# Final RMS norm and output stage of the two-layer RetNet/HGRN2/conv-FFN kernel: how the weighted residual is held before it is transposed out

A Trainium2 kernel in Tile, reviewed for correctness before it was run.

## The reference

~~~python
import math
import jax, jax.numpy as jnp
from jax import lax
import numpy as np
D_MODEL = 1024
BATCH = 1
SEQ = 1024
DEPTH = 2
HEAD_DIM = 128
RET_HEADS = D_MODEL // (2 * HEAD_DIM)
RET_DK = HEAD_DIM
RET_DV = HEAD_DIM
HGRN_HEADS = D_MODEL // (2 * HEAD_DIM)
HGRN_DK = HEAD_DIM
HGRN_DV = HEAD_DIM
RET_WIDTH = RET_HEADS * RET_DV
HGRN_WIDTH = HGRN_HEADS * HGRN_DV
MIX_WIDTH = RET_WIDTH + HGRN_WIDTH
RET_QK_W = RET_HEADS * RET_DK
HGRN_QK_W = HGRN_HEADS * HGRN_DK
SPLIT_SIZES = (RET_QK_W, RET_QK_W, RET_WIDTH, RET_WIDTH,
               HGRN_QK_W, HGRN_QK_W, HGRN_WIDTH, HGRN_WIDTH)
IN_COLS = sum(SPLIT_SIZES)
D_FF = 2816
CONV_WIDTH = 3
CHUNK = 64
ROPE_BASE = 10000.0
EPS = 1e-6
N_MOD = 6
kernel_name = 'hymba_style_retnet_hgrn2_convffn_adaln'
def rms_norm(x, w):
    xf = x.astype(jnp.float32)
    y = xf * lax.rsqrt(jnp.mean(xf * xf, axis=-1, keepdims=True) + EPS)
    return (y * w.astype(jnp.float32)).astype(x.dtype)
def head_norm(o, w):
    H, D = o.shape[-2], o.shape[-1]
    y = o * lax.rsqrt(jnp.mean(o * o, axis=-1, keepdims=True) + EPS)
    return y * w.astype(jnp.float32).reshape(H, D)
def rotary(x, cos, sin):
    x1, x2 = jnp.split(x, 2, axis=-1)
    c = cos[None, :, None, :]
    s = sin[None, :, None, :]
    return jnp.concatenate([x1 * c - x2 * s, x1 * s + x2 * c], axis=-1)
def to_chunks(t):
    B, S, H, D = t.shape
    n = S // CHUNK
    return t.astype(jnp.float32).reshape(B, n, CHUNK, H, D).transpose(1, 0, 3, 2, 4)
def from_chunks(t):
    n, B, H, C, D = t.shape
    return t.transpose(1, 0, 3, 2, 4).reshape(B, n * C, H, D)
def retention_chunkwise(q, k, v, log_gamma):
    qc, kc, vc = to_chunks(q), to_chunks(k), to_chunks(v)
    B, H, DK, DV = qc.shape[1], qc.shape[2], qc.shape[4], vc.shape[4]
    pos = jnp.arange(CHUNK, dtype=jnp.float32)
    lg = log_gamma.astype(jnp.float32)[:, None]
    rel = pos[:, None] - pos[None, :]
    decay_mask = jnp.where(rel[None] >= 0, jnp.exp(lg[:, :, None] * jnp.maximum(rel, 0.0)[None]), 0.0)
    q_decay = jnp.exp(lg * (pos + 1.0))[None, :, :, None]
    k_decay = jnp.exp(lg * (CHUNK - 1.0 - pos))[None, :, :, None]
    chunk_decay = jnp.exp(lg[:, 0] * CHUNK)[None, :, None, None]
    def step(state, inp):
        qi, ki, vi = inp
        scores = jnp.einsum('bhid,bhjd->bhij', qi, ki) * decay_mask[None]
        intra = jnp.einsum('bhij,bhjv->bhiv', scores, vi)
        inter = jnp.einsum('bhid,bhdv->bhiv', qi, state) * q_decay
        new_state = state * chunk_decay + jnp.einsum('bhjd,bhjv->bhdv', ki * k_decay, vi)
        return new_state, intra + inter
    init = jnp.zeros((B, H, DK, DV), jnp.float32)
    _, out = lax.scan(step, init, (qc, kc, vc))
    return from_chunks(out)
def hgrn2_chunkwise(q, log_f, k, v):
    qc, lfc, kc, vc = to_chunks(q), to_chunks(log_f), to_chunks(k), to_chunks(v)
    B, H, DK, DV = qc.shape[1], qc.shape[2], qc.shape[4], vc.shape[4]
    causal = jnp.tril(jnp.ones((CHUNK, CHUNK), dtype=bool))[:, :, None]
    def step(state, inp):
        qi, lfi, ki, vi = inp
        b = jnp.cumsum(lfi, axis=-2)
        diff = b[:, :, :, None, :] - b[:, :, None, :, :]
        decay = jnp.where(causal, jnp.exp(jnp.where(causal, diff, 0.0)), 0.0)
        scores = jnp.sum(qi[:, :, :, None, :] * ki[:, :, None, :, :] * decay, axis=-1)
        intra = jnp.einsum('bhij,bhjv->bhiv', scores, vi)
        inter = jnp.einsum('bhid,bhdv->bhiv', qi * jnp.exp(b), state)
        b_last = b[:, :, -1:, :]
        new_state = state * jnp.exp(b_last)[:, :, 0, :, None] + jnp.einsum('bhjd,bhjv->bhdv', ki * jnp.exp(b_last - b), vi)
        return new_state, intra + inter
    init = jnp.zeros((B, H, DK, DV), jnp.float32)
    _, out = lax.scan(step, init, (qc, lfc, kc, vc))
    return from_chunks(out)
def hybrid_mixer(h, w_in, w_out, ret_norm_w, hgrn_norm_w, lb, cos, sin, log_gamma):
    B, S, _ = h.shape
    proj = h @ w_in
    idx = np.cumsum(SPLIT_SIZES)[:-1].tolist()
    rq, rk, rv, rg, hq, hf, hi, hg = jnp.split(proj, idx, axis=-1)
    rq = rotary(rq.reshape(B, S, RET_HEADS, RET_DK).astype(jnp.float32), cos, sin)
    rk = rotary(rk.reshape(B, S, RET_HEADS, RET_DK).astype(jnp.float32), cos, sin) * (RET_DK ** -0.5)
    rv = rv.reshape(B, S, RET_HEADS, RET_DV)
    r_out = retention_chunkwise(rq, rk, rv, log_gamma)
    r_out = head_norm(r_out, ret_norm_w) * jax.nn.silu(rg.astype(jnp.float32).reshape(B, S, RET_HEADS, RET_DV))
    z = hf.astype(jnp.float32).reshape(B, S, HGRN_HEADS, HGRN_DK)
    lbh = lb.astype(jnp.float32).reshape(HGRN_HEADS, HGRN_DK)
    log_f = jax.nn.log_sigmoid(z) + jnp.log1p(lbh * jnp.exp(-z))
    k_in = (1.0 - lbh) * jax.nn.sigmoid(-z)
    q_h = jax.nn.silu(hq.astype(jnp.float32).reshape(B, S, HGRN_HEADS, HGRN_DK))
    v_h = hi.reshape(B, S, HGRN_HEADS, HGRN_DV)
    g_out = hgrn2_chunkwise(q_h, log_f, k_in, v_h)
    g_out = head_norm(g_out, hgrn_norm_w) * jax.nn.silu(hg.astype(jnp.float32).reshape(B, S, HGRN_HEADS, HGRN_DV))
    merged = jnp.concatenate([r_out.reshape(B, S, RET_WIDTH), g_out.reshape(B, S, HGRN_WIDTH)], axis=-1)
    return merged.astype(h.dtype) @ w_out
def conv_ffn(h, w_gate, w_val, conv_w, conv_b, w_down):
    a = h @ w_gate
    S = a.shape[1]
    ap = jnp.pad(a, ((0, 0), (CONV_WIDTH - 1, 0), (0, 0)))
    acc = conv_b[None, None, :] + ap[:, 0:S] * conv_w[0]
    for j in range(1, CONV_WIDTH):
        acc = acc + ap[:, j:j + S] * conv_w[j]
    return (jax.nn.silu(acc) * (h @ w_val)) @ w_down
def setup_inputs(seed: int = 0) -> dict:
    key = jax.random.key(seed)
    ks = jax.random.split(key, 20)
    f32 = jnp.float32
    nrm = lambda k, shape, s: (jax.random.normal(k, shape, f32) * s).astype(f32)
    return {
        'x': nrm(ks[0], (BATCH, SEQ, D_MODEL), 1.0),
        'c': nrm(ks[1], (BATCH, D_MODEL), 1.0),
        'w_in': nrm(ks[2], (DEPTH, D_MODEL, IN_COLS), D_MODEL ** -0.5),
        'w_out': nrm(ks[3], (DEPTH, MIX_WIDTH, D_MODEL), MIX_WIDTH ** -0.5),
        'ret_norm_w': 1.0 + nrm(ks[4], (DEPTH, RET_WIDTH), 0.02),
        'hgrn_norm_w': 1.0 + nrm(ks[5], (DEPTH, HGRN_WIDTH), 0.02),
        'hgrn_lb_logits': nrm(ks[6], (DEPTH, HGRN_HEADS * HGRN_DK), 0.1),
        'norm1_w': 1.0 + nrm(ks[7], (DEPTH, D_MODEL), 0.02),
        'norm2_w': 1.0 + nrm(ks[8], (DEPTH, D_MODEL), 0.02),
        'ada_w': nrm(ks[9], (DEPTH, D_MODEL, N_MOD * D_MODEL), 0.5 * D_MODEL ** -0.5),
        'ada_b': nrm(ks[10], (DEPTH, N_MOD * D_MODEL), 0.01),
        'w_gate': nrm(ks[11], (DEPTH, D_MODEL, D_FF), D_MODEL ** -0.5),
        'w_val': nrm(ks[12], (DEPTH, D_MODEL, D_FF), D_MODEL ** -0.5),
        'conv_w': nrm(ks[13], (DEPTH, CONV_WIDTH, D_FF), CONV_WIDTH ** -0.5),
        'conv_b': nrm(ks[14], (DEPTH, D_FF), 0.01),
        'w_down': nrm(ks[15], (DEPTH, D_FF, D_MODEL), D_FF ** -0.5),
        'final_norm_w': 1.0 + nrm(ks[16], (D_MODEL,), 0.02),
    }
def reference(x, c, w_in, w_out, ret_norm_w, hgrn_norm_w, hgrn_lb_logits, norm1_w, norm2_w,
              ada_w, ada_b, w_gate, w_val, conv_w, conv_b, w_down, final_norm_w):
    S = x.shape[1]
    pos = jnp.arange(S, dtype=jnp.float32)
    inv_freq = ROPE_BASE ** (-jnp.arange(0, RET_DK, 2, dtype=jnp.float32) / RET_DK)
    ang = pos[:, None] * inv_freq[None, :]
    cos, sin = jnp.cos(ang), jnp.sin(ang)
    log_gamma = jnp.log(1.0 - jnp.exp2(-5.0 - jnp.arange(RET_HEADS, dtype=jnp.float32)))
    p = jax.nn.softmax(hgrn_lb_logits.astype(jnp.float32), axis=0)
    lower_bounds = jnp.cumsum(p, axis=0) - p[0:1]
    c_act = jax.nn.silu(c)
    for l in range(DEPTH):
        mod = (c_act @ ada_w[l] + ada_b[l])[:, None, :]
        sh1, sc1, g1, sh2, sc2, g2 = jnp.split(mod, N_MOD, axis=-1)
        h = rms_norm(x, norm1_w[l]) * (1.0 + sc1) + sh1
        x = x + g1 * hybrid_mixer(h, w_in[l], w_out[l], ret_norm_w[l], hgrn_norm_w[l],
                                  lower_bounds[l], cos, sin, log_gamma)
        h = rms_norm(x, norm2_w[l]) * (1.0 + sc2) + sh2
        x = x + g2 * conv_ffn(h, w_gate[l], w_val[l], conv_w[l], conv_b[l], w_down[l])
    return rms_norm(x, final_norm_w)
_drawn_inputs = setup_inputs
def setup_inputs(seed=0):
    import zlib
    import numpy as np
    out = dict(_drawn_inputs(seed))
    spreads = {}
    factors = {'ret_norm_w': 8.0,
     'hgrn_norm_w': 8.0,
     'hgrn_lb_logits': 8.0,
     'norm1_w': 5.877,
     'norm2_w': 6.495,
     'ada_b': 3.247,
     'conv_b': 34.894,
     'final_norm_w': 8.183}
    for name, (base, spread) in spreads.items():
        noise = np.random.default_rng([zlib.crc32(name.encode()), seed]).standard_normal(out[name].shape)
        drawn = base * np.exp(spread * noise) if base else spread * noise
        out[name] = __import__('jax').numpy.asarray(drawn.astype(out[name].dtype))
    for name, factor in factors.items():
        out[name] = (out[name] * factor).astype(out[name].dtype)
    return out
~~~

## The kernel before

This version gave wrong values:

~~~text
output 0 (1, 1024, 1024): relative error 1.031e+00 (under 2e-2 is asked for); farthest at (0, 82, 275): -5.226062297821045 for 65.80391693115234
~~~

~~~python
import math
from contextlib import ExitStack, contextmanager
import concourse.bass as bass
import concourse.tile as tile
from concourse import mybir
from concourse.masks import make_identity
from concourse._compat import with_exitstack
F32 = mybir.dt.float32
F32R = mybir.dt.float32r
I32 = mybir.dt.int32
U8 = mybir.dt.uint8
AF = mybir.ActivationFunctionType
ALU = mybir.AluOpType
P = 128
D = 1024
S = 1024
KT = D // P
DEPTH = 2
HEADS = 4
D_FF = 2816
FT = D_FF // P
C = 128
NCH = S // C
EPS = 1e-6
LEVELS = 7
HALF = 512
GROUPS = (4, 4, 4, 4, 3, 3)
NZ = 10
NA = 11
NACT = 5
HP = 4000
@with_exitstack
def kernel_body(
    ctx: ExitStack,
    tc: tile.TileContext,
    x_in, c_in, w_in, w_out, ret_norm_w, hgrn_norm_w, lb_logits, norm1_w, norm2_w,
    ada_w, ada_b, w_gate, w_val, conv_w, conv_b, w_down, final_w,
    cos_c, sin_c, dmask_c, dec_c, hmask_c, sel_c,
    out,
):
    nc = tc.nc
    V, A, G, T = nc.vector, nc.scalar, nc.gpsimd, nc.tensor
    gammas = [1.0 - 2.0 ** (-5 - h) for h in range(HEADS)]
    const = ctx.enter_context(tc.tile_pool(name="const", bufs=1))
    stg = ctx.enter_context(tc.tile_pool(name="stg", bufs=3))
    small = ctx.enter_context(tc.tile_pool(name="small", bufs=2))
    psum = ctx.enter_context(tc.tile_pool(name="psum", bufs=2, space=bass.MemoryType.PSUM))
    dram = ctx.enter_context(tc.tile_pool(name="dram", bufs=1, space=bass.MemoryType.DRAM))
    def hp():
        return tc.high_priority(offset=HP)
    zt = [const.tile([P, S], F32, name=f"z{i}") for i in range(NZ)]
    zfree = list(range(NZ))
    class Z:
        def __init__(self):
            self.i = zfree.pop(0)
            self.t = zt[self.i]
        def free(self):
            zfree.append(self.i)
    acts_free = []
    def open_mixer(l):
        st = ExitStack()
        pool = st.enter_context(tc.tile_pool(name=f"mix{l}", bufs=1, reuse_waits="tile"))
        for i in range(NA):
            zt.append(pool.tile([P, S], F32, name=f"m{l}_{i}"))
            zfree.append(len(zt) - 1)
        return st
    def close_mixer(st):
        assert all(i in zfree for i in range(len(zt) - NA, len(zt)))
        for i in range(len(zt) - NA, len(zt)):
            zfree.remove(i)
        st.close()
    def open_ffn(l):
        st = ExitStack()
        pool = st.enter_context(tc.tile_pool(name=f"ffn{l}", bufs=1, reuse_waits="tile"))
        acts_free[:] = [(pool.tile([P, S], F32R, name=f"ah{l}_{i}"), pool.tile([P, S], F32R, name=f"al{l}_{i}"))
                        for i in range(NACT)]
        return st
    def mm_ps(name):
        return psum.tile([P, S], F32, tag="mm", bufs=2, name=name)
    def at_ps(name):
        return psum.tile([P, HALF], F32, tag="at", bufs=4, name=name)
    ident = const.tile([P, P], F32, name="ident")
    make_identity(nc, ident)
    onec = const.tile([P, 1], F32, name="onec")
    V.memset(onec, 1.0)
    hhi = const.tile([P, 2, KT, HALF], F32R, name="hhi")
    hlo = const.tile([P, 2, KT, HALF], F32R, name="hlo")
    vec_a = [("c", c_in.rearrange("b (r p) -> (b r) p", p=P), 8)]
    vec_a += [("n1", norm1_w.rearrange("l (r p) -> (l r) p", p=P), 16),
              ("n2", norm2_w.rearrange("l (r p) -> (l r) p", p=P), 16),
              ("fw", final_w.rearrange("(r p) -> r p", p=P), 8),
              ("rw", ret_norm_w.rearrange("l (r p) -> (l r) p", p=P), 8),
              ("hw", hgrn_norm_w.rearrange("l (r p) -> (l r) p", p=P), 8),
              ("lg", lb_logits.rearrange("l (r p) -> (l r) p", p=P), 8),
              ("cb", conv_b.rearrange("l (r p) -> (l r) p", p=P), 44)]
    cw_rows = conv_w.rearrange("l j (r p) -> (l j r) p", p=P)
    vec_b = [("ab", ada_b.rearrange("l (r p) -> (l r) p", p=P), 96)]
    vec_c = [("cw0", cw_rows[0:66], 66)]
    vec_d = [("cw1", cw_rows[66:132], 66)]
    col = {}
    for gi, grp in enumerate((vec_a, vec_b, vec_c, vec_d)):
        z = Z()
        n = sum(g[2] for g in grp)
        r0 = 0
        cols = const.tile([P, n], F32, name=f"cols{gi}")
        for name, ap, k in grp:
            nc.scalar.dma_start(out=z.t[r0:r0 + k, 0:P], in_=ap)
            col[name] = (cols, r0)
            r0 += k
        ps = at_ps(f"vps{gi}")
        T.transpose(ps[:, 0:n], z.t[0:n, 0:P], ident[0:n, 0:n])
        V.tensor_copy(out=cols, in_=ps[:, 0:n])
        z.free()
    def cl(name, i, n=1):
        t, r0 = col[name]
        return t[:, r0 + i:r0 + i + n]
    cact = const.tile([P, KT], F32, name="cact")
    A.activation(cact, cl("c", 0, 8), AF.Silu)
    mod = const.tile([P, DEPTH * 48], F32, name="mod")
    def ada_block(l, b):
        acc = Z()
        a = acc.t[:, 0:HALF]
        for kp in range(4):
            raw = stg.tile([P, S], F32, tag="raw", bufs=3, name=f"aw{l}_{b}_{kp}")
            rv = raw[:, :].rearrange("p (a n) -> p a n", a=2)
            nc.sync.dma_start(
                out=rv,
                in_=ada_w[l, kp * 256:(kp + 1) * 256, b * HALF:(b + 1) * HALF].rearrange("(a p) n -> p a n", p=P))
            for j in range(2):
                k = kp * 2 + j
                if k == 0:
                    V.tensor_scalar_mul(a, rv[:, 0, :], cact[:, 0:1])
                else:
                    V.scalar_tensor_tensor(out=a, in0=rv[:, j, :], scalar=cact[:, k:k + 1], in1=a,
                                           op0=ALU.mult, op1=ALU.add)
        ps = at_ps(f"aps{l}_{b}")
        for j in range(4):
            T.matmul(ps[:, j:j + 1], a[:, j * P:(j + 1) * P], onec, start=True, stop=True)
        o = l * 48 + b * 4
        V.tensor_tensor(out=mod[:, o:o + 4], in0=ps[:, 0:4], in1=cl("ab", o, 4), op=ALU.add)
        acc.free()
    modA = const.tile([P, DEPTH * 16], F32, name="modA")
    def ada_scale(l, which):
        o = l * 48 + (8 if which == 0 else 32)
        d = l * 16 + which * 8
        w = cl("n1" if which == 0 else "n2", l * 8, 8)
        V.scalar_tensor_tensor(out=modA[:, d:d + 8], in0=mod[:, o:o + 8], scalar=1.0, in1=w,
                               op0=ALU.add, op1=ALU.mult)
    def load_x(half):
        nat = []
        for b in range(4):
            z = Z()
            nc.gpsimd.dma_start(out=z.t, in_=x_in[half * HALF + b * P: half * HALF + (b + 1) * P, :])
            nat.append(z)
        for d in range(KT):
            ps = at_ps(f"xps{half}_{d}")
            for b in range(4):
                T.transpose(ps[:, b * P:(b + 1) * P], nat[b].t[:, d * P:(d + 1) * P], ident)
            dst = xs[d].t[:, half * HALF:(half + 1) * HALF]
            if d % 2:
                V.tensor_copy(out=dst, in_=ps)
            else:
                A.activation(dst, ps, AF.Copy)
        for z in nat:
            z.free()
    def rsqrt_cols(v, y, w):
        V.tensor_scalar(out=y.bitcast(I32), in0=v.bitcast(I32), scalar1=-0.5, scalar2=1597463007.0,
                        op0=ALU.mult, op1=ALU.add)
        for _ in range(3):
            V.tensor_mul(w, y, y)
            V.scalar_tensor_tensor(out=w, in0=w, scalar=-0.5, in1=v, op0=ALU.mult, op1=ALU.mult)
            V.scalar_tensor_tensor(out=y, in0=w, scalar=1.5, in1=y, op0=ALU.add, op1=ALU.mult)
    def token_rstd(half, nm):
        sl = slice(half * HALF, (half + 1) * HALF)
        z = Z()
        z2 = Z()
        acc, sqs = z.t[:, 0:HALF], (z.t[:, HALF:S], z2.t[:, 0:HALF])
        for d in range(KT):
            if d == 0:
                A.activation(acc, xs[d].t[:, sl], AF.Square)
            else:
                sq = sqs[d % 2]
                A.activation(sq, xs[d].t[:, sl], AF.Square)
                V.tensor_add(acc, acc, sq)
        ps = at_ps(f"nps{nm}")
        for b in range(4):
            T.matmul(ps[:, b:b + 1], acc[:, b * P:(b + 1) * P], onec, start=True, stop=True)
        st = small.tile([P, 12], F32, tag="nst", name=f"nst{nm}")
        v, y, w = st[:, 0:4], st[:, 4:8], st[:, 8:12]
        V.tensor_scalar(out=v, in0=ps[:, 0:4], scalar1=1.0 / D, scalar2=EPS, op0=ALU.mult, op1=ALU.add)
        rsqrt_cols(v, y, w)
        z.free()
        z2.free()
        return y
    def norm(half, l, which):
        nm = f"{l}_{which}_{half}"
        sl = slice(half * HALF, (half + 1) * HALF)
        y = token_rstd(half, nm)
        ps = at_ps(f"rT{nm}")
        T.transpose(ps[0:4, 0:P], y, ident)
        rT = small.tile([4, P], F32, tag="rT", name=f"rTs{nm}")
        V.tensor_copy(out=rT, in_=ps[0:4, 0:P])
        rb = at_ps(f"rb{nm}")
        for b in range(4):
            T.matmul(rb[:, b * P:(b + 1) * P], sel[:, b, :], rT, start=True, stop=True)
        z = Z()
        for d in range(KT):
            t = z.t[:, (d % 2) * HALF:(d % 2 + 1) * HALF]
            V.scalar_tensor_tensor(out=t, in0=xs[d].t[:, sl], scalar=modA[:, l * 16 + which * 8 + d:][:, 0:1], in1=rb,
                                   op0=ALU.mult, op1=ALU.mult)
            sh = mod[:, l * 48 + which * 24 + d:][:, 0:1]
            A.activation(hhi[:, half, d, :], t, AF.Identity, bias=sh)
            V.scalar_tensor_tensor(out=hlo[:, half, d, :], in0=t, scalar=sh, in1=hhi[:, half, d, :],
                                   op0=ALU.add, op1=ALU.subtract)
        z.free()
    def stage(src, a, b, nm):
        raw = stg.tile([P, S], F32, tag="raw", bufs=3, name=f"raw{nm}")
        hi = stg.tile([P, S], F32R, tag="whi", name=f"whi{nm}")
        lo = stg.tile([P, S], F32R, tag="wlo", name=f"wlo{nm}")
        n = a * b
        with hp():
            nc.sync.dma_start(out=raw[:, 0:n].rearrange("p (a b) -> p a b", a=a), in_=src)
            A.activation(hi[:, 0:n], raw[:, 0:n], AF.Copy)
            V.tensor_tensor(out=lo[:, 0:n], in0=raw[:, 0:n], in1=hi[:, 0:n], op=ALU.subtract)
        return (hi[:, 0:n].rearrange("p (a b) -> p a b", a=a), lo[:, 0:n].rearrange("p (a b) -> p a b", a=a))
    def wcols(w, l, n0, nm):
        return stage(w[l, :, n0:n0 + P].rearrange("(k p) n -> p k n", p=P), KT, P, nm)
    def gemm_half(ps, wh, wl, half, order):
        last = len(order) - 1
        for i, k in enumerate(order):
            rh, rl = hhi[:, half, k, :], hlo[:, half, k, :]
            T.matmul(ps, wh[:, k, :], rh, start=i == 0, stop=False)
            T.matmul(ps, wh[:, k, :], rl, start=False, stop=False)
            T.matmul(ps, wl[:, k, :], rh, start=False, stop=i == last)
    def unit(w, l, n0, nm):
        wh, wl = wcols(w, l, n0, nm)
        ps = mm_ps(f"u{nm}")
        for half in range(2):
            gemm_half(ps[:, half * HALF:(half + 1) * HALF], wh, wl, half, range(KT))
        return ps
    def transpose8(src, nm, evac):
        dst = Z()
        for hb in range(2):
            ps = at_ps(f"tp{nm}_{hb}")
            for c in range(4):
                cc = hb * 4 + c
                T.transpose(ps[:, c * C:(c + 1) * C], src[:, cc * C:(cc + 1) * C], ident)
            evac(dst.t[:, hb * HALF:(hb + 1) * HALF], ps)
        return dst
    def copy_evac(o, i):
        A.activation(o, i, AF.Copy)
    def states(kn, vn, decay, nm):
        st = Z()
        for hb in range(2):
            n = 4 if hb == 0 else 3
            ps = at_ps(f"kv{nm}_{hb}")
            for c in range(n):
                cc = hb * 4 + c
                T.matmul(ps[:, c * C:(c + 1) * C], kn[:, cc * C:(cc + 1) * C], vn[:, cc * C:(cc + 1) * C],
                         start=True, stop=True)
            for c in range(n):
                cc = hb * 4 + c
                o = st.t[:, cc * C:(cc + 1) * C]
                if cc == 0:
                    V.tensor_copy(out=o, in_=ps[:, 0:C])
                else:
                    V.scalar_tensor_tensor(out=o, in0=st.t[:, (cc - 1) * C:cc * C], scalar=decay(cc),
                                           in1=ps[:, c * C:(c + 1) * C], op0=ALU.mult, op1=ALU.add)
        return st
    def outputs(sT, vn, q, st, odec, wcol, dst, nm):
        ops = []
        ss = small.tile([P, 32], F32, tag="hst", name=f"hst{nm}")
        jz = Z()
        for hb in range(2):
            ps = at_ps(f"o{nm}_{hb}")
            ops.append(ps)
            for c in range(4):
                cc = hb * 4 + c
                o = ps[:, c * C:(c + 1) * C]
                cs = slice(cc * C, (cc + 1) * C)
                T.matmul(o, sT[:, cs], vn[:, cs], start=True, stop=cc == 0)
                if cc:
                    T.matmul(o, q[:, cs], st[:, (cc - 1) * C:cc * C], start=False, stop=True)
            for c in range(4):
                cc = hb * 4 + c
                A.activation(jz.t[:, cc * C:(cc + 1) * C], ps[:, c * C:(c + 1) * C], AF.Square,
                             scale=1.0 if odec is None else odec, accum_out=ss[:, cc:cc + 1])
        v, y, w = ss[:, 8:16], ss[:, 16:24], ss[:, 24:32]
        V.tensor_scalar(out=v, in0=ss[:, 0:8], scalar1=1.0 / C, scalar2=EPS, op0=ALU.mult, op1=ALU.add)
        rsqrt_cols(v, y, w)
        if odec is not None:
            V.tensor_scalar_mul(y, y, odec)
        for hb in range(2):
            V.tensor_mul(jz.t[:, hb * HALF:(hb + 1) * HALF].rearrange("p (c t) -> p c t", c=4),
                         ops[hb][:, :].rearrange("p (c t) -> p c t", c=4),
                         y[:, hb * 4:hb * 4 + 4].unsqueeze(2).to_broadcast([P, 4, C]))
        for hb in range(2):
            ps = at_ps(f"ot{nm}_{hb}")
            for c in range(4):
                cc = hb * 4 + c
                T.transpose(ps[:, c * C:(c + 1) * C], jz.t[:, cc * C:(cc + 1) * C], ident)
            A.activation(dst.t[:, hb * HALF:(hb + 1) * HALF], ps, AF.Copy, scale=wcol)
        jz.free()
    def rotary(ps, nm):
        r, sw = Z(), Z()
        with hp():
            V.tensor_mul(r.t, ps, cosT)
            A.activation(sw.t[0:64, :], ps[64:128, :], AF.Copy)
            A.activation(sw.t[64:128, :], ps[0:64, :], AF.Copy)
        G.tensor_mul(sw.t, sw.t, sinS)
        V.tensor_add(r.t, r.t, sw.t)
        sw.free()
        return r
    def ret_head(l, h, dst):
        nm = f"r{l}_{h}"
        q = rotary(unit(w_in, l, h * P, nm + "q"), nm + "q")
        k = rotary(unit(w_in, l, 512 + h * P, nm + "k"), nm + "k")
        vps = unit(w_in, l, 1024 + h * P, nm + "v")
        vT = Z()
        with hp():
            A.activation(vT.t, vps, AF.Copy)
        kdec = dec[:, h:h + 1]
        kn = transpose8(k.t, nm + "k", lambda o, i: A.activation(o, i, AF.Copy, scale=kdec))
        vn = transpose8(vT.t, nm + "v", copy_evac)
        vT.free()
        sT = Z()
        for hb in range(2):
            ps = at_ps(f"s{nm}_{hb}")
            for c in range(4):
                cs = slice((hb * 4 + c) * C, (hb * 4 + c + 1) * C)
                T.matmul(ps[:, c * C:(c + 1) * C], k.t[:, cs], q.t[:, cs], start=True, stop=True)
            V.tensor_mul(sT.t[:, hb * HALF:(hb + 1) * HALF].rearrange("p (c t) -> p c t", c=4),
                         ps[:, :].rearrange("p (c t) -> p c t", c=4),
                         dmask[:, h:h + 1, :].to_broadcast([P, 4, C]))
        k.free()
        st = states(kn.t, vn.t, lambda c: float(gammas[h] ** C), nm)
        kn.free()
        outputs(sT.t, vn.t, q.t, st.t, dec[:, 4 + h:5 + h], cl("rw", l * 4 + h), dst, nm)
        for t in (sT, vn, q, st):
            t.free()
    def hgrn_head(l, h, dst):
        nm = f"h{l}_{h}"
        ol, lb = omlb[:, l * 4 + h:l * 4 + h + 1], lbc[:, l * 4 + h:l * 4 + h + 1]
        zps = unit(w_in, l, 2560 + h * P, nm + "f")
        f, k = Z(), Z()
        with hp():
            A.activation(f.t, zps, AF.Sigmoid)
            A.activation(k.t, zps, AF.Sigmoid, scale=-1.0)
        f1 = Z()
        mk = small.tile([P, S], U8, tag="mk", bufs=1, name=f"mk{nm}")
        V.tensor_scalar(out=mk, in0=f.t, scalar1=0.5, scalar2=None, op0=ALU.is_gt)
        V.tensor_scalar_mul(k.t, k.t, ol)
        V.tensor_scalar(out=f.t, in0=f.t, scalar1=ol, scalar2=lb, op0=ALU.mult, op1=ALU.add)
        V.tensor_scalar(out=f1.t, in0=k.t, scalar1=-1.0, scalar2=1.0, op0=ALU.mult, op1=ALU.add)
        V.copy_predicated(f.t, mk, f1.t)
        f1.free()
        qps = unit(w_in, l, 2048 + h * P, nm + "q")
        q = Z()
        with hp():
            A.activation(q.t, qps, AF.Silu)
        vps = unit(w_in, l, 3072 + h * P, nm + "v")
        vT = Z()
        with hp():
            A.activation(vT.t, vps, AF.Copy)
        qp = Z()
        V.tensor_mul(qp.t, q.t, f.t)
        tt = Z()
        tl = [f.t[:, :]]
        o = 0
        for i in range(LEVELS):
            n = S >> (i + 1)
            prev = tl[-1].rearrange("p (b t) -> p b t", t=2)
            cur = tt.t[:, o:o + n]
            V.tensor_mul(cur.unsqueeze(2), prev[:, :, 0:1], prev[:, :, 1:2])
            tl.append(cur)
            o += n
        vn = transpose8(vT.t, nm + "v", copy_evac)
        vT.free()
        sT = Z()
        for hb in range(2):
            ps = at_ps(f"d{nm}_{hb}")
            for c in range(4):
                cs = slice((hb * 4 + c) * C, (hb * 4 + c + 1) * C)
                T.matmul(ps[:, c * C:(c + 1) * C], k.t[:, cs], q.t[:, cs], start=True, stop=True)
            V.tensor_mul(sT.t[:, hb * HALF:(hb + 1) * HALF].rearrange("p (c t) -> p c t", c=4),
                         ps[:, :].rearrange("p (c t) -> p c t", c=4),
                         ident[:, :].unsqueeze(1).to_broadcast([P, 4, C]))
        q.free()
        for i in range(LEVELS):
            s = 1 << i
            ps = at_ps(f"l{nm}_{i}")
            for c in range(NCH):
                cs = slice(c * C, (c + 1) * C)
                T.matmul(ps[:, c * 64:(c + 1) * 64].rearrange("p (b t) -> p b t", t=s), k.t[:, cs],
                         qp.t[:, cs].rearrange("p (b t) -> p b t", t=s)[:, 1::2, :], start=True, stop=True)
            V.copy_predicated(sT.t[:, :].rearrange("p (b t) -> p b t", t=s)[:, 1::2, :],
                              hmask[:, i, :].rearrange("p (b t) -> p b t", t=s),
                              ps[:, :].rearrange("p (b t) -> p b t", t=s))
            nb = S // (2 * s)
            tv = tl[i].rearrange("p (b t) -> p b t", t=2)
            kv = k.t[:, :].rearrange("p (b t) -> p b t", t=s)[:, 0::2, :]
            qv = qp.t[:, :].rearrange("p (b t) -> p b t", t=s)[:, 1::2, :]
            V.tensor_mul(qv, qv, tv[:, :, 0:1].to_broadcast([P, nb, s]))
            V.tensor_mul(kv, kv, tv[:, :, 1:2].to_broadcast([P, nb, s]))
        f.free()
        kn = transpose8(k.t, nm + "k", copy_evac)
        k.free()
        tlast = tl[LEVELS]
        st = states(kn.t, vn.t, lambda c: tlast[:, c:c + 1], nm)
        kn.free()
        tt.free()
        outputs(sT.t, vn.t, qp.t, st.t, None, cl("hw", l * 4 + h), dst, nm)
        for t in (sT, vn, qp, st):
            t.free()
    mixer = open_mixer(0)
    xs = [Z() for _ in range(KT)]
    load_x(0)
    for b in (2, 0, 3, 1):
        ada_block(0, b)
    ada_scale(0, 0)
    load_x(1)
    sel = const.tile([4, 4, P], F32, name="sel")
    nc.scalar.dma_start(out=sel, in_=sel_c.rearrange("a (b p) -> a b p", b=4))
    cosT = const.tile([P, S], F32, name="cosT")
    sinS = const.tile([P, S], F32, name="sinS")
    dmask = const.tile([P, HEADS, C], F32, name="dmask")
    dec = const.tile([P, 8], F32, name="dec")
    hmask = const.tile([P, LEVELS, HALF], U8, name="hmask")
    nc.gpsimd.dma_start(out=cosT, in_=cos_c)
    nc.gpsimd.dma_start(out=sinS, in_=sin_c)
    nc.gpsimd.dma_start(out=dmask, in_=dmask_c.rearrange("p (h c) -> p h c", h=HEADS))
    nc.gpsimd.dma_start(out=dec, in_=dec_c)
    z = Z()
    nc.gpsimd.dma_start(out=z.t[:, 0:LEVELS * 64], in_=hmask_c)
    for i in range(LEVELS):
        V.tensor_copy(out=hmask[:, i, :].rearrange("p (c t) -> p c t", c=NCH),
                      in_=z.t[:, i * 64:(i + 1) * 64].unsqueeze(1).to_broadcast([P, NCH, 64]))
    z.free()
    lbc = const.tile([P, DEPTH * HEADS], F32, name="lbc")
    omlb = const.tile([P, DEPTH * HEADS], F32, name="omlb")
    ex = const.tile([P, DEPTH * HEADS], F32, name="ex")
    sm = const.tile([P, 8], F32, name="sm")
    V.tensor_tensor(out=sm[:, 0:4], in0=cl("lg", 0, 4), in1=cl("lg", 4, 4), op=ALU.max)
    for l in range(DEPTH):
        V.tensor_tensor(out=ex[:, l * 4:l * 4 + 4], in0=cl("lg", l * 4, 4), in1=sm[:, 0:4], op=ALU.subtract)
    A.activation(ex, ex, AF.Exp)
    V.tensor_add(sm[:, 0:4], ex[:, 0:4], ex[:, 4:8])
    V.reciprocal(sm[:, 4:8], sm[:, 0:4])
    for l in range(DEPTH):
        V.tensor_mul(ex[:, l * 4:l * 4 + 4], ex[:, l * 4:l * 4 + 4], sm[:, 4:8])
    V.tensor_copy(out=sm[:, 0:4], in_=ex[:, 0:4])
    for l in range(DEPTH):
        if l:
            V.tensor_add(sm[:, 0:4], sm[:, 0:4], ex[:, l * 4:l * 4 + 4])
        V.tensor_tensor(out=lbc[:, l * 4:l * 4 + 4], in0=sm[:, 0:4], in1=ex[:, 0:4], op=ALU.subtract)
    V.tensor_scalar(out=omlb, in0=lbc, scalar1=-1.0, scalar2=1.0, op0=ALU.mult, op1=ALU.add)
    norm(0, 0, 0)
    norm(1, 0, 0)
    for l in range(DEPTH):
        if l:
            mixer = open_mixer(l)
        spill = dram.tile([KT, P, S], F32, name=f"spill{l}")
        for d in range(KT):
            nc.gpsimd.dma_start(out=spill[d], in_=xs[d].t)
        for d in range(KT):
            xs[d].free()
        m = {}
        todo = [b for b in ((4, 5, 6, 7, 8, 9, 10, 11) if l == 0 else ())]
        for h in range(HEADS):
            m[4 + h] = Z()
            hgrn_head(l, h, m[4 + h])
            if todo:
                ada_block(l, todo.pop(0))
            m[h] = Z()
            ret_head(l, h, m[h])
            if todo:
                ada_block(l, todo.pop(0))
        if l == 0:
            ada_scale(l, 1)
        order = []
        for h in range(HEADS):
            order += [4 + h, h]
        for i in order:
            n0 = 1536 + i * P if i < 4 else 3584 + (i - 4) * P
            gps = unit(w_in, l, n0, f"g{l}_{i}")
            sg = Z()
            with hp():
                A.activation(sg.t, gps, AF.Silu)
            V.tensor_mul(m[i].t, m[i].t, sg.t)
            sg.free()
        for i in order:
            src = m[i].t[:, :].rearrange("p (h n) -> p h n", h=2)
            A.activation(hhi[:, :, i, :], src, AF.Copy)
            V.tensor_tensor(out=hlo[:, :, i, :], in0=src, in1=hhi[:, :, i, :], op=ALU.subtract)
            m[i].free()
        close_mixer(mixer)
        xs = [Z() for _ in range(KT)]
        for d in range(KT):
            nc.gpsimd.dma_start(out=xs[d].t, in_=spill[d])
        def resid(ps, d, sl, gate):
            with hp():
                V.scalar_tensor_tensor(out=xs[d].t[:, sl], in0=ps, scalar=mod[:, l * 48 + gate + d:][:, 0:1],
                                       in1=xs[d].t[:, sl], op0=ALU.mult, op1=ALU.add)
        for n in range(5):
            wh, wl = wcols(w_out, l, n * P, f"wo{l}_{n}")
            ps = mm_ps(f"wo{l}_{n}")
            for half in range(2):
                gemm_half(ps[:, half * HALF:(half + 1) * HALF], wh, wl, half, order)
            resid(ps, n, slice(0, S), 16)
        tail = {n: wcols(w_out, l, n * P, f"wo{l}_{n}") for n in range(5, KT)}
        for half in range(2):
            for n in range(5, KT):
                ps = at_ps(f"wo{l}_{n}_{half}")
                gemm_half(ps, *tail[n], half, order)
                resid(ps, n, slice(half * HALF, (half + 1) * HALF), 16)
            norm(half, l, 1)
        ffn = open_ffn(l)
        ada_todo = list(range(12)) if l + 1 < DEPTH else []
        def ffn_tile(ft, nm):
            gps = unit(w_gate, l, ft * P, nm + "g")
            tmp = Z()
            cw = [cl(f"cw{l}", j * FT + ft) for j in range(3)]
            with hp():
                A.activation(tmp.t, gps, AF.Identity, bias=cl("cb", l * FT + ft), scale=cw[2])
                V.scalar_tensor_tensor(out=tmp.t[:, 1:], in0=gps[:, 0:S - 1], scalar=cw[1], in1=tmp.t[:, 1:],
                                       op0=ALU.mult, op1=ALU.add)
                V.scalar_tensor_tensor(out=tmp.t[:, 2:], in0=gps[:, 0:S - 2], scalar=cw[0], in1=tmp.t[:, 2:],
                                       op0=ALU.mult, op1=ALU.add)
                A.activation(tmp.t, tmp.t, AF.Silu)
            vps = unit(w_val, l, ft * P, nm + "v")
            hi, lo = acts_free.pop(0)
            with hp():
                V.tensor_mul(tmp.t, vps, tmp.t)
                A.activation(hi, tmp.t, AF.Copy)
                V.tensor_tensor(out=lo, in0=tmp.t, in1=hi, op=ALU.subtract)
            tmp.free()
            return hi, lo
        def down_mm(ps, wh, wl, j, acts, half):
            sl = slice(half * HALF, (half + 1) * HALF)
            last = len(acts) - 1
            for i, (hi, lo) in enumerate(acts):
                a, b = wh[:, i, j * P:(j + 1) * P], wl[:, i, j * P:(j + 1) * P]
                rh, rl = hi[:, sl], lo[:, sl]
                T.matmul(ps, a, rh, start=i == 0, stop=False)
                T.matmul(ps, a, rl, start=False, stop=False)
                T.matmul(ps, b, rh, start=False, stop=i == last)
        def down_stage(f0, acts, dp, nm):
            k = len(acts)
            return stage(w_down[l, f0 * P:(f0 + k) * P, dp * 256:(dp + 1) * 256].rearrange("(k p) n -> p k n", p=P),
                         k, 256, nm)
        def down(f0, acts, nm):
            for dp in range(4):
                wh, wl = down_stage(f0, acts, dp, f"{nm}_{dp}")
                for j in range(2):
                    d = dp * 2 + j
                    ps = mm_ps(f"{nm}_{d}")
                    for half in range(2):
                        down_mm(ps[:, half * HALF:(half + 1) * HALF], wh, wl, j, acts, half)
                    resid(ps, d, slice(0, S), 40)
            acts_free.extend(acts)
        pend = None
        ft = 0
        for gi, k in enumerate(GROUPS):
            acts = []
            f0 = ft
            for j in range(k):
                acts.append(ffn_tile(ft, f"f{l}_{ft}"))
                ft += 1
                if ada_todo and ft % 2:
                    ada_block(l + 1, ada_todo.pop(0))
                if j == 0 and pend is not None:
                    down(*pend)
                    pend = None
            pend = (f0, acts, f"dn{l}_{gi}")
        while ada_todo:
            ada_block(l + 1, ada_todo.pop(0))
        if l + 1 < DEPTH:
            ada_scale(l + 1, 0)
            ada_scale(l + 1, 1)
        f0, acts, nm = pend
        for half in range(2):
            sl = slice(half * HALF, (half + 1) * HALF)
            for dp in range(4):
                wh, wl = down_stage(f0, acts, dp, f"{nm}_{dp}_{half}")
                for j in range(2):
                    d = dp * 2 + j
                    ps = at_ps(f"{nm}_{d}_{half}")
                    down_mm(ps, wh, wl, j, acts, half)
                    resid(ps, d, sl, 40)
            if l + 1 < DEPTH:
                norm(half, l + 1, 0)
            else:
                y = token_rstd(half, f"fin{half}")
                xw = []
                for d in range(0, KT, 2):
                    z = Z()
                    for j in range(2):
                        A.activation(z.t[:, j * HALF:(j + 1) * HALF], xs[d + j].t[:, sl], AF.Copy,
                                     scale=cl("fw", d + j))
                        xw.append(z.t[:, j * HALF:(j + 1) * HALF])
                    if j:
                        z.free()
                for b in range(4):
                    o = Z()
                    for hb in range(2):
                        ps = at_ps(f"fo{half}_{b}_{hb}")
                        for j in range(4):
                            T.transpose(ps[:, j * P:(j + 1) * P], xw[hb * 4 + j][:, b * P:(b + 1) * P], ident)
                        dst = o.t[:, hb * HALF:(hb + 1) * HALF]
                        if hb:
                            V.tensor_scalar_mul(dst, ps, y[:, b:b + 1])
                        else:
                            A.activation(dst, ps, AF.Copy, scale=y[:, b:b + 1])
                    nc.sync.dma_start(out=out[half * HALF + b * P: half * HALF + (b + 1) * P, :], in_=o.t)
                    o.free()
        ffn.close()
def _constants():
    import numpy as np
    f32 = np.float32
    pos = np.arange(S, dtype=f32)
    inv = (f32(10000.0) ** (-np.arange(0, P, 2, dtype=f32) / f32(P))).astype(f32)
    ang = (pos[:, None] * inv[None, :]).astype(f32)
    cos, sin = np.cos(ang).T.astype(f32), np.sin(ang).T.astype(f32)
    cos_t = np.concatenate([cos, cos], axis=0)
    sin_t = np.concatenate([-sin, sin], axis=0)
    j = np.arange(C)
    scale = P ** -0.5
    dmask = np.zeros((P, HEADS, C))
    dec = np.zeros((P, 8))
    for h in range(HEADS):
        g = 1.0 - 2.0 ** (-5 - h)
        dmask[:, h, :] = np.where(j[None, :] >= j[:, None], (g ** -(j + 1.0))[:, None] * scale, 0.0)
        dec[:, h] = g ** (C - 1.0 - j) * scale
        dec[:, 4 + h] = g ** (j + 1.0)
    hm = np.zeros((P, LEVELS, 64))
    for i in range(LEVELS):
        s = 1 << i
        b = np.arange(64) // s
        hm[:, i, :] = (j[:, None] >= b * 2 * s) & (j[:, None] < b * 2 * s + s)
    sel = np.zeros((4, 4, P))
    for b in range(4):
        sel[b, b, :] = 1.0
    r = lambda a, n: np.ascontiguousarray(a.reshape(n, -1).astype(f32))
    return {"cos": r(cos_t, P), "sin": r(sin_t, P), "dmask": r(dmask, P), "dec": r(dec, P),
            "hmask": r(hm, P), "sel": r(sel, 4)}
_INS = ['x', 'c', 'w_in', 'w_out', 'ret_norm_w', 'hgrn_norm_w', 'hgrn_lb_logits', 'norm1_w', 'norm2_w',
        'ada_w', 'ada_b', 'w_gate', 'w_val', 'conv_w', 'conv_b', 'w_down', 'final_norm_w']
_OUTS = [((1024, 1024), 'float32')]
def kernel(**inputs):
    import numpy as _np
    import concourse.bacc as _bacc
    import concourse.tile as _tile
    from concourse import mybir as _mybir
    from concourse.bass_utils import run_bass_kernel_spmd as _run
    nc = _bacc.Bacc("TRN2", target_bir_lowering=False, num_devices=1)
    arrays, args = {}, []
    vals = {k: _np.ascontiguousarray(inputs[k]) for k in _INS}
    vals["x"] = vals["x"].reshape(S, D)
    vals.update(_constants())
    for name, a in vals.items():
        arrays[f"in_{name}_dram"] = a
        args.append(nc.dram_tensor(f"in_{name}_dram", a.shape, _mybir.dt.from_np(a.dtype), kind="ExternalInput").ap())
    for i, (shape, dtype) in enumerate(_OUTS):
        dt = _mybir.dt.from_np(_np.dtype(dtype))
        args.append(nc.dram_tensor(f"out_{i}_dram", shape, dt, kind="ExternalOutput").ap())
    with _tile.TileContext(nc) as tc:
        kernel_body(tc, *args)
    r = _run(nc, [arrays], core_ids=[0])
    return r.results[0]["out_0_dram"].reshape(1, S, D)
~~~

## The change

The last stage turns the residual, kept with the model dimension on partitions, into token-major rows scaled by the token's reciprocal RMS and by `final_norm_w`. The weight is a per-partition column in the stored layout, so it is applied before the transpose, and the token factor `y[:, b:b+1]` is applied when PSUM is evacuated. The new version multiplies the weight into the `xs` tiles in place, because the residual is not needed again. Only the output staging tile `o` then draws on the pool of scratch tiles.

~~~diff
--- before.py
+++ after.py
@@ -590,23 +590,17 @@
             if l + 1 < DEPTH:
                 norm(half, l + 1, 0)
             else:
                 y = token_rstd(half, f"fin{half}")
-                xw = []
-                for d in range(0, KT, 2):
-                    z = Z()
-                    for j in range(2):
-                        A.activation(z.t[:, j * HALF:(j + 1) * HALF], xs[d + j].t[:, sl], AF.Copy,
-                                     scale=cl("fw", d + j))
-                        xw.append(z.t[:, j * HALF:(j + 1) * HALF])
-                    if j:
-                        z.free()
+                for d in range(KT):
+                    A.activation(xs[d].t[:, sl], xs[d].t[:, sl], AF.Copy, scale=cl("fw", d))
                 for b in range(4):
                     o = Z()
                     for hb in range(2):
                         ps = at_ps(f"fo{half}_{b}_{hb}")
                         for j in range(4):
-                            T.transpose(ps[:, j * P:(j + 1) * P], xw[hb * 4 + j][:, b * P:(b + 1) * P], ident)
+                            T.transpose(ps[:, j * P:(j + 1) * P],
+                                        xs[hb * 4 + j].t[:, half * HALF + b * P:half * HALF + (b + 1) * P], ident)
                         dst = o.t[:, hb * HALF:(hb + 1) * HALF]
                         if hb:
                             V.tensor_scalar_mul(dst, ps, y[:, b:b + 1])
                         else:
~~~

## The check

The check is the build for the chip, then a run in the instruction-level simulator with its race detector on. The run must end, and the outputs must be finite and agree with the reference within bounds. The ways it can end:

A. it passes
B. a data race: two accesses to the same memory (SBUF, PSUM or DRAM) that nothing orders, a PSUM bank conflict among them
C. a semaphore race: a wait that different increments can meet, or an increment or clear that is not ordered with a wait and can change what the wait sees
D. deadlock or hang: instructions wait on each other for ever, whether the build finds the cycle, the simulator stops, or the run times out
E. NaN or inf turns up in an output or on the way
F. wrong values: finite, but they differ from the reference by more than the check allows
G. a read of memory that was never written or still holds another tile's data, or an access out of bounds
H. the build refuses the kernel: no space, an operand or instruction that the hardware rules do not allow, or a check of the builder such as low-precision accumulation
I. the chip stops the program with an error

## The review, before the run

**Scratch tiles.** After `close_mixer` ten `zt` tiles remain. `xs = [Z() for _ in range(KT)]` holds eight, so two are free. The old loop took four tiles for `xw` and freed each at once, so two physical tiles carried four weighted pairs, and `o = Z()` then overwrote the same two. Now `token_rstd` takes both free tiles and returns them, and the output loop takes one at a time for `o`. No live value is in a freed tile.

**Does the old fault explain the old error?** Call the two tiles a and b. After the old loop, a held d=4,5 and b held d=6,7. Count squared error per 128x128 block: about 2 for another d's data, about 1 for stale output rescaled by a small rstd, 0 for correct.
- b=0 gives 4·2 + 1 + 0·3 = 9.
- b=1 gives 2 + 2·2 + 2 + 1 + 0 = 9.
- b=2 and b=3 give 8 each.

The sum is 34 over 32 blocks, and sqrt(34/32) = 1.031, which is the reported number. The worst element (82, 275) lies in d=2, b=0, a swapped block. If the rest of the kernel were badly wrong, the four blocks counted as correct would add about 8, giving about 1.15. The residual reaching this stage therefore looks right, though this count alone cannot resolve errors near 2e-2.

**In-place scaling.** `A.activation(xs[d].t[:, sl], xs[d].t[:, sl], AF.Copy, scale=cl("fw", d))` has identical input and output patterns, like the existing `A.activation(tmp.t, tmp.t, AF.Silu)`. The squares in `token_rstd` read `xs` earlier in program order, so Tile's write-after-read dependency keeps the statistics on unweighted values. The transposes wait on the activation as read-after-write.

**Two trips of `half`.** Trip 0 scales columns 0:512 only. Trip 1's `resid(ps, d, sl, 40)` and `token_rstd` touch columns 512:1024 only. No element is weighted twice, and no later reader needs the unweighted residual: this branch runs only when `l + 1 == DEPTH`. A whole-tile dependency would only delay the trip-1 residual add.

**Indices.** The source is `xs[hb * 4 + j]`, columns `half * HALF + b * P` for 128 tokens. It lands at PSUM columns `j*P` and output columns `hb*512 + j*128`, which is d·128. Rows are `half*HALF + b*P`, and `y[:, b:b+1]` holds those tokens on partitions. The result is x·w·rstd, as in `rms_norm`.

**PSUM.** Each `fo` tile is one 2 KiB bank, four fp32 transposes wide, with nothing accumulated, as in `load_x`. The `at` tag still has four buffers and the same order of first writes. The evacuating engine's read and the next PE write are ordered by the tile release.

**Output DMA.** `o` alternates between the two free tiles. Reuse two trips later waits on the DMA that read it, because Tile tracks the const tile's accesses.

**`y` lifetime.** It sits in `nst`, bufs=2. The two halves take different slots, and release waits for the last evacuation.

**Build and deadlock.** No new tile, tag or pool is added, and the new dependencies point forward in program order. Operand forms (`Copy` with a column scale, fp32 transpose against `ident`) were already accepted. The old version built and ran as far as the comparison.

**Numerics upstream.** The hi/lo F32R products keep three terms. The HGRN decay uses products of f without division. The retention mask grows to about 58 and is undone by `dec`. Three Newton steps follow the integer rsqrt seed, which is enough. The conv taps `cw[2]`, `cw[1]`, `cw[0]` match shifts 0, 1 and 2.

**Least trusted place.** The in-place overwrite of `xs` across the two halves; the disjoint column slices close it. What remains is a small upstream error hidden under the old large one.

Chances: A 92%, B 1%, C 0.5%, D 1%, E 0.5%, F 4%, G 0.5%, H 0.4%, I 0.1%.

Forecast: A

## The result

The version passed the check.

## Why

**What the earlier run decides.** The old tail needed four scratch tiles for `xw` alone when only two were free. Ten `zt` tiles (`NZ = 10`, from the `const` pool) remain usable after `close_mixer`, and `xs = [Z() for _ in range(KT)]` holds eight. In the old loop `if j:` was always true after the inner loop, so each `z` was freed at once. Call the two free tiles a and b. They were handed out a, b, a, b, and ended with blocks 4,5 in a and 6,7 in b. The output tile `o = Z()` then took a and b in turn while `xw` still pointed into them.

Counting squared error per 128-column block gives 9, 9, 8 and 8 for `b` = 0 to 3, or 34 over 32 blocks. This takes about 2 for a swapped block, about 1 for stale output (the rstd that rescales it being small) and 0 for a correct one. The root is 1.031, and the run reported 1.031e+00. The farthest element, (0, 82, 275), is token block 0 and d = 2, a swapped block.

The new version passes, and this tail is all that changed. The upstream stages are unchanged text, and the output computed from them agrees within the bound.

**Why no guard spoke in the old version.** `Z.free()` only appends an index to a Python list. The tile itself lives in the `const` pool to the end, so no slot is released, and the reads were of validly written, properly ordered bytes. The run ended in wrong values.

**In-place weight.** `A.activation(xs[d].t[:, sl], xs[d].t[:, sl], AF.Copy, scale=cl("fw", d))` stands after `y = token_rstd(half, f"fin{half}")`. Tile orders the overwrite behind the squares and the transposes behind the overwrite. Had the loop stood before `token_rstd`, the mean square would have included the weight.

**Two trips of `half`.** The slice `sl` keeps trip 0 in columns 0:512. Trip 1's `resid(ps, d, sl, 40)`, statistics and scaling use 512:1024. Had the activation taken the whole tile, columns 512:1024 would have been weighted before their last residual add and again in trip 1.

**Transpose columns.** The source tile `xs` holds all 1024 tokens along its columns, where an `xw` slice held the 512 of one half, so it needs `half * HALF + b * P`. The old `b * P` alone would have written tokens 0 to 511 into the second half of the output.

**Output tile.** `o` draws on the two free tiles, and nothing else in the tail holds one at that time. Reuse two trips later writes a tile that the output DMA read, which Tile tracks. Keeping the four old tiles and freeing them after the loop would not have worked either: the third `Z()` would have popped an empty list.

**PSUM.** `at` holds four one-bank tiles and `mm` two two-bank tiles, eight banks in all. Each `fo` tile is four transposes of 128 fp32 columns, and nothing accumulates.

**Not settled.** The result gives no error figure, so the margin under 2e-2 is unknown. The printed error does not name its norm; the four-digit match supports a root-mean-square ratio. Whether Tile orders the two halves of `xs` by slice or by whole tile is not shown; either gives the right values.

## On a chip

The pass is a simulator result, not a chip run. The Trainium skill's page "ScalarE: Activation LUTs" gives table-generation budgets of 40 ULP for sigmoid and 400 for exp, far inside 2e-2 for one evaluation. Its budget table names none for Silu, which the kernel also uses, and nothing shown measures this kernel's F32R hi/lo split or its integer rsqrt seed on silicon.

## The review in hindsight

The forecast was right. The deciding step was the block count: "The sum is 34 over 32 blocks, and sqrt(34/32) = 1.031, which is the reported number." It turned the old error into a test of the explanation, and the check of (82, 275) as a swapped block agreed with it. That spoke against a gross fault in the unchanged upstream code before this version was run. It could do no more: an error of ten per cent in the four correct blocks would give sqrt(34.04/32), which still prints as 1.031. The review also said correctly that the count cannot resolve errors near 2e-2.

The other necessary step was the slice argument for the two trips: trip 0 scales columns 0:512 only, and trip 1 touches 512:1024 only.

One small statement is inexact. "The retention mask grows to about 58" leaves out a factor: `_constants` multiplies the mask by `scale = P ** -0.5`. The power alone reaches about 58 for the first head, and the table entry about 5.1. The conclusion does not depend on it.

The review did not say why the old fault showed up as wrong values and not as a refused read. The cause is visible in `Z.free()`, which never releases a slot.

## What to carry to other kernels

When a kernel keeps its own free list over long-lived tiles, count the tiles held at once against those free at that line. An early return to such a list can pass every ordering check and show only as wrong numbers, as the old version did.

When a fix moves work in place, check that every reader that needs the old value stands before the overwrite, and that a loop over slices touches each element once. Where an earlier version reported an error, predict that figure from the suspected fault; a match to several digits supports that explanation and speaks against a gross error in the code that was left alone, but a smaller error can still hide under the large one.
